# A change to a kernel

A Trainium2 kernel in Tile. Each change is traced through the code before it is run; then its result is given, and at the end why.

## The inputs

From the reference program:

~~~python
D_MODEL = 1024
BATCH = 1
SEQ = 2048
DEPTH = 1
D_MIX = D_MODEL
D_ATTN = D_MIX // 2
HEAD_DIM = 64
N_HEADS = D_ATTN // HEAD_DIM
N_KV_HEADS = 2
Q_PER_KV = N_HEADS // N_KV_HEADS
D_KV = N_KV_HEADS * HEAD_DIM
WINDOW = 128
BLOCK = 128
D_SSM = D_MIX - D_ATTN
SSM_GROUP = 16
N_SSM_GROUPS = D_SSM // SSM_GROUP
STATE = 64
D_IN = D_ATTN + 2 * D_KV + D_SSM
N_EXPERTS = 32
TOP_K = 4
D_FF = D_MODEL
SWIGLU_LIMIT = 7.0
SWIGLU_ALPHA = 1.702
EPS = 1e-6
NEG_INF = -1e30
kernel_name = "hybrid_swa_s5_moe_adaln_block"
~~~

The reference program's inputs, by name, type and shape:

~~~text
x: float32 [1, 2048, 1024]
c: float32 [1, 1024]
w_ada: float32 [1, 1024, 6144]
b_ada: float32 [1, 6144]
norm_mix: float32 [1, 1024]
w_in: float32 [1, 1024, 1280]
b_in: float32 [1, 1280]
q_norm: float32 [1, 64]
k_norm: float32 [1, 64]
sinks: float32 [1, 8]
lam_re: float32 [1, 32, 64]
lam_im: float32 [1, 32, 64]
log_dt: float32 [1, 32]
b_re: float32 [1, 32, 64, 16]
b_im: float32 [1, 32, 64, 16]
c_re: float32 [1, 32, 16, 64]
c_im: float32 [1, 32, 16, 64]
d_skip: float32 [1, 512]
w_glu: float32 [1, 512, 512]
b_glu: float32 [1, 512]
attn_out_norm: float32 [1, 512]
ssm_out_norm: float32 [1, 512]
w_out: float32 [1, 1024, 1024]
norm_ffn: float32 [1, 1024]
w_router: float32 [1, 1024, 32]
b_router: float32 [1, 32]
w_gate_up: float32 [1, 32, 1024, 2048]
b_gate_up: float32 [1, 32, 2048]
w_down: float32 [1, 32, 1024, 1024]
b_down: float32 [1, 32, 1024]
~~~

## The kernel

This version passes the check below. Parts that the changes do not touch are left out, as marked.

~~~python
import math
from contextlib import ExitStack
import numpy as np
import concourse.bass as bass
import concourse.tile as tile
from concourse import mybir
from concourse.bass import ds
from concourse._compat import with_exitstack
F32 = mybir.dt.float32
F16 = mybir.dt.float16
I32 = mybir.dt.int32
U32 = mybir.dt.uint32
AF = mybir.ActivationFunctionType
OP = mybir.AluOpType
AX = mybir.AxisListType
PSUM = bass.MemoryType.PSUM
T = 2048
D = 1024
NT = T // 128
KD = D // 128
HQ, HKV, DH = 8, 2, 64
DQ, DKV, DU = 512, 128, 512
DIN = DQ + 2 * DKV + DU
NG, GH, NS = 32, 16, 64
NP = NG // 2
LC = 8
NC = 128
HALF = T // 2
E = 32
FF = 1024
EPS = 1e-6
SW = 64.0
PASS = ((0, 0), (0, 1), (1, 0))
# ... lines 34 to 42 stand in the diff
    V, A, G, PE = nc.vector, nc.scalar, nc.gpsimd, nc.tensor
    rawp = ctx.enter_context(tc.tile_pool(name="eraw", bufs=1, reuse_waits="tile"))
    wp = ctx.enter_context(tc.tile_pool(name="ew", bufs=1, reuse_waits="tile"))
# ... lines 46 to 61 stand in the diff
            if kind == "g":
                nc.sync.dma_start(raw.rearrange("p (k f) -> p k f", k=8),
                                  wgu[ds(expert[e], 1)].rearrange("o (k p) f -> p (o k) f", p=128)[:, :, j * 256:(j + 1) * 256])
            else:
                nc.sync.dma_start(raw.rearrange("p (k f) -> p k f", k=2),
                                  wdn[ds(expert[e], 1)].rearrange("o (k p) f -> p (o k) f", p=128)[:, 2 * j:2 * j + 2, :])
    def piece(st):
        _, kind, j = st
        raw = RAW[pos[st] % NRAW]
        if kind == "g":
# ... lines 72 to 88 stand in the diff
    yield
    for j in range(4):
        high((0, "g", j))
        low((0, "g", j))
        yield
    while "go" not in ready:
        yield
    xp = ctx.enter_context(tc.tile_pool(name="ex", bufs=1, reuse_waits="tile"))
    xT = [xp.tile([128, 8, 512], F16, name=f"xT{i}") for i in range(2)]
    wp2 = ctx.enter_context(tc.tile_pool(name="ew2", bufs=1, reuse_waits="tile"))
    wk = ctx.enter_context(tc.tile_pool(name="ewk", bufs=2, reuse_waits="tile"))
    ps = ctx.enter_context(tc.tile_pool(name="eps", bufs=2, space=PSUM, reuse_waits="tile"))
    psl = ctx.enter_context(tc.tile_pool(name="epl", bufs=1, space=PSUM, reuse_waits="tile"))
    GU += [wp2.tile([128, 8, 2, 256], F16, name=f"gu{j}") for j in range(4, 8)]
    WD = [wp2.tile([128, 2, 2, 1024], F16, name=f"wd{j}") for j in range(4)]
    g2b, ut = ready["g2b"], ready["ut"]
# ... lines 105 to 338 stand in the diff
    dbg = dbg or {}
    u_d = nc.dram_tensor("u_scratch", [T, DU], F32, kind="Internal").ap()
    at_d = nc.dram_tensor("attn_scratch", [T, 2 * DQ], F16, kind="Internal").ap()
    h2s = nc.dram_tensor("h2_scratch", [T, 2 * D], F16, kind="Internal").ap()
    tbl = nc.dram_tensor("slot_scratch", [E * T, 2], I32, kind="Internal").ap()
    bgd = nc.dram_tensor("bias_scratch", [E, 128, 16], F32, kind="Internal").ap()
    kp = ctx.enter_context(tc.tile_pool(name="const", bufs=1))
# ... lines 346 to 352 stand in the diff
        rows["go"] = True
        if not stop:
            for _ in ex:
                pass
@with_exitstack
def mixer(mix: ExitStack, tc, ctx, a, out, u_d, at_d, h2s, tbl, bgd, id16, g2b, mask, rows, ex, dbg, stop):
    nc = tc.nc
    V, A, G, PE = nc.vector, nc.scalar, nc.gpsimd, nc.tensor
    mp = mix.enter_context(tc.tile_pool(name="mconst", bufs=1, side="right"))
    ps = mix.enter_context(tc.tile_pool(name="ps", bufs=8, space=PSUM))
    def bank(dt=F32):
        return ps.tile([128, 512 if dt == F32 else 1024], dt, name="bank")
# ... lines 365 to 367 left out
    jp = mp.tile([128, 128], I32, name="jp")
    G.iota(jp, pattern=[[1, 128]], base=0, channel_multiplier=-1)
    id32 = mp.tile([128, 128], F32, name="id32")
    V.tensor_scalar(id32, jp, 0.0, None, op0=OP.is_equal)
    V.tensor_scalar(id16, jp, 0.0, None, op0=OP.is_equal)
    tri16 = mp.tile([128, 128], F16, name="tri16")
    V.tensor_scalar(tri16, jp, 0.0, None, op0=OP.is_gt)
    ones16 = mp.tile([128, 128], F16, name="ones16")
    V.memset(ones16, 1.0)
    ones32 = mp.tile([128, 128], F32, name="ones32")
    V.memset(ones32, 1.0)
    def newton(pool, m, tag, fill=()):
        n = m.shape[1]
        v, y, t = (pool.tile([128, n], F32, name=tag + s) for s in "vyt")
        def other():
            if fill:
                fill.pop(0)()
        V.tensor_scalar(v, m, EPS, None, op0=OP.add)
        other()
        V.tensor_scalar(t.bitcast(I32), v.bitcast(I32), 1, None, op0=OP.logical_shift_right)
        V.tensor_scalar(v, v, -0.5, None, op0=OP.mult)
        V.tensor_scalar(y.bitcast(I32), t.bitcast(I32), -1.0, float(0x5F3759DF), op0=OP.mult, op1=OP.add)
        other()
        for _ in range(3):
            if n == 1:
                V.scalar_tensor_tensor(t, y, v, y, op0=OP.mult, op1=OP.mult)
            else:
                V.tensor_tensor(t, y, y, op=OP.mult)
                other()
                V.tensor_tensor(t, t, v, op=OP.mult)
            other()
            V.scalar_tensor_tensor(y, t, 1.5, y, op0=OP.add, op1=OP.mult)
            other()
        return y
    def bcast_load(dst, src_row, n, q=None):
        (q or nc.scalar).dma_start(dst, col_ap(src_row, 0, [[0, 128], [1, n]]))
# ... lines 404 to 412 left out
    RC = tp.tile([128, NP, 129], F32, name="RC")
    RS = tp.tile([128, NP, 129], F32, name="RS")
    rho = tp.tile([128, NP], F32, name="rho")
    TTf = tp.tile([128, NP * 2 * LC * GH], F32, name="TT")
    TT = TTf.rearrange("q (p j t h) -> q p j t h", j=2, t=LC, h=GH)
# ... lines 418 to 434 left out
    pq0 = prep.enter_context(tc.tile_pool(name="prep", bufs=1, side="right"))
    def nt(name, *shape):
        return q.tile([128, *(shape or (NP,))], F32, name=name)
    st = [dict() for _ in range(NT)]
# ... lines 439 to 452 left out
    cts = [pq0.tile([128, 2, 64], F32, name=f"ct{i}") for i in range(4)]
    B0, B1 = (q.tile([128, NP, GH], F32, name=n_, bufs=2) for n_ in ("Fr", "Fi"))
    load_x(0)
    def small_loads():
# ... lines 457 to 460 left out
        for r0, src, n in ((16, a["b_in"], 10), (0, a["norm_ffn"], 8), (8, a["attn_out_norm"], 4), (12, a["ssm_out_norm"], 4)):
# ... lines 462 to 465 left out
        for dst, src, n in ((gq, a["q_norm"], DH), (gkb, a["k_norm"], DH), (snk, a["sinks"], HQ)):
            bcast_load(dst, src, n, nc.sync)
            yield
        for i, ct in enumerate(cts):
# ... lines 470 to 494 left out
    def across(dst_of, src, n):
        for c0 in range(0, n, 512):
            c1 = min(n, c0 + 512)
# ... lines 498 to 500 left out
    def from_cols(dst, c0, n):
        for b in range(0, n, 4):
            m = min(4, n - b)
            dg = pq0.tile([128, 512], F32, name="dg")
# ... lines 505 to 541 left out
    MAGIC = 12582912.0
# ... lines 543 to 587 left out
        G.tensor_tensor(t1, lr, dt, op=OP.mult)
        two, p = expm1_parts(t1, "eb")
        em1, mag = nt("em1"), nt("mag")
        G.tensor_tensor(em1, two, p, op=OP.mult)
        G.tensor_scalar(t1, two, -1.0, None, op0=OP.add)
        G.tensor_tensor(em1, em1, t1, op=OP.add)
        times_e(mag, two, p)
        th = nt("th")
        G.tensor_tensor(th, li, dt, op=OP.mult)
        G.tensor_scalar(t1, th, 1.0 / (2 * math.pi), MAGIC, op0=OP.mult, op1=OP.add)
        G.tensor_scalar(t1, t1, MAGIC, None, op0=OP.subtract)
        mul_add(th, t1, -6.28125, th)
        mul_add(th, t1, -(2 * math.pi - 6.28125), th)
        G.tensor_scalar(th, th, 0.125, None, op0=OP.mult)
        G.tensor_tensor(t2, th, th, op=OP.mult)
# ... lines 603 to 608 left out
        G.tensor_tensor(sn, sn, th, op=OP.mult)
        series(vv, (132.0, 90.0, 56.0, 30.0, 12.0))
        G.tensor_tensor(vv, vv, t2, op=OP.mult)
        G.tensor_scalar(vv, vv, 0.5, None, op0=OP.mult)
        for _ in range(3):
# ... lines 614 to 618 left out
        G.tensor_tensor(t1, em1, vv, op=OP.mult)
        G.tensor_tensor(lb1, em1, t1, op=OP.subtract)
        G.tensor_tensor(lb1, lb1, vv, op=OP.subtract)
        G.tensor_tensor(lbi, mag, sn, op=OP.mult)
        rd = nt("rd")
        G.tensor_tensor(t1, lr, lr, op=OP.mult)
        G.tensor_tensor(rd, li, li, op=OP.mult)
        G.tensor_tensor(rd, rd, t1, op=OP.add)
        G.tensor_tensor(t1, mag, mag, op=OP.mult)
        G.tensor_tensor(t1, t1, t1, op=OP.mult)
        G.tensor_tensor(rho, t1, t1, op=OP.mult)
# ... lines 630 to 650 left out
        G.tensor_tensor(t1, lb1, lr, op=OP.mult)
        G.tensor_tensor(t3, lbi, li, op=OP.mult)
        G.tensor_tensor(t1, t1, t3, op=OP.add)
        G.tensor_tensor(cr, t1, rd, op=OP.mult)
        G.tensor_tensor(t1, lbi, lr, op=OP.mult)
        G.tensor_tensor(t3, lb1, li, op=OP.mult)
        G.tensor_tensor(t1, t1, t3, op=OP.subtract)
        G.tensor_tensor(ci, t1, rd, op=OP.mult)
# ... lines 659 to 661 left out
        for i, ct in enumerate(cts):
# ... lines 663 to 672 left out
    def b_matrices():
# ... lines 674 to 676 left out
        G.tensor_tensor(x1, B0, crb, op=OP.mult)
        G.tensor_tensor(x2, B1, cib, op=OP.mult)
        G.tensor_tensor(Br, x1, x2, op=OP.subtract)
        G.tensor_tensor(x1, B1, crb, op=OP.mult)
        G.tensor_tensor(x2, B0, cib, op=OP.mult)
        G.tensor_tensor(Bi, x1, x2, op=OP.add)
# ... lines 683 to 687 left out
        def products(b, Fr, Fi, CB):
            pk = bank()
            for i in range(NBT):
                p_ = b * NBT + i
                pf = bank()
                for r, Fx in enumerate((Fr, Fi)):
                    fx = Fx[:, i].rearrange("q t h -> q (t h)")
                    PE.transpose(pf[:, r * 128:r * 128 + 128], fx, id32)
                    PE.matmul(pk[:, i * 32:i * 32 + 32], fx, CB[:, i, r].rearrange("q j h -> q (j h)"),
                              start=r == 0, stop=r == 1)
                A.activation(FT[:, p_].rearrange("q r n -> q (r n)"), pf[:, :256], AF.Copy)
            A.activation(Kt[:, b * NBT:b * NBT + NBT].rearrange("q p j h -> q (p j h)"), pk[:, :NBT * 32], AF.Copy)
        behind = None
        for b in range(NP // NBT):
# ... lines 702 to 704 left out
            CB = CBs[b % 2]
# ... lines 706 to 723 left out
            behind = b, Fr, Fi, CB
# ... lines 725 to 728 left out
        for _ in range(3):
# ... lines 730 to 784 left out
        for q_, src in enumerate((xh, xl)):
# ... lines 786 to 796 left out
        for _ in g:
# ... lines 798 to 808 left out
    for n, _ in enumerate(af):
# ... lines 810 to 821 left out
    for _ in small:
# ... lines 823 to 828 left out
    for n, _ in enumerate(load_win()):
# ... lines 830 to 836 left out
    ap_ = aph.enter_context(tc.tile_pool(name="ap", bufs=1, side="right", reuse_waits="tile"))
# ... lines 838 to 858 left out
        A.activation(sq, qk, AF.Square, scale=1 / 8.0)
# ... lines 860 to 865 left out
    def proj_u(i):
        p = proj(i, 768, 1280)
        ut = ap_.tile([128, DU], F32, name="ut")
# ... lines 869 to 922 left out
        V.tensor_tensor(es, snk, nb, op=OP.add)
# ... lines 924 to 939 left out
        V.tensor_tensor(den, den, es, op=OP.add)
# ... lines 941 to 1012 left out
    NB = 4
# ... lines 1014 to 1017 left out
    def toeplitz():
# ... lines 1019 to 1021 left out
        G.tensor_tensor(kt, kt, dv, op=OP.add)
        shi, sh = x4[2][:, 512:864], xl.bitcast(F32)[:, :352]
        G.iota(shi.bitcast(I32), pattern=[[1, 352]], base=-112, channel_multiplier=-1)
        V.tensor_scalar(sh, shi.bitcast(I32), 0.0, None, op0=OP.is_equal)
        yield
        for t in range(LC):
# ... lines 1028 to 1030 left out
            dst, src = TT[:, :, :, t, :].rearrange("q p j h -> q (p j) h"), px.rearrange("q (g h) -> q g h", h=GH)
# ... lines 1032 to 1047 left out
    for _ in range(8):
# ... lines 1049 to 1116 left out
        for _ in range(n):
# ... lines 1118 to 1158 left out
    sw = tabs.enter_context(tc.tile_pool(name="sw", bufs=2, side="right", reuse_waits="tile"))
    us.append(sw.tile([128, D], F32, name="u3", bufs=1))
    carry = [sw.tile([128, NP], F32, name=f"carry{q_}", bufs=1) for q_ in range(2)]
    bcast_load(bgl, a["b_glu"], DU, nc.sync)
    def mod_row(dst, i, h, new):
        dg = new()
# ... lines 1165 to 1180 left out
        G.tensor_tensor(w, w, g1b, op=OP.mult)
# ... lines 1182 to 1208 left out
    def weights():
        g1, g2 = ([mod_row(d, i, h, wst) for h in range(2)] for d, i in ((g1b, 0), (g2b, 3)))
# ... lines 1211 to 1213 left out
        while queue or active:
            for it in list(active):
                if next(it, 0) == 0:
                    active.remove(it)
            if queue:
                active.append(queue.pop(0))
                next(active[-1])
            yield
        nc.sync.dma_start(bgd.rearrange("e p c -> p e c"), bgu.rearrange("p e j q -> p e (j q)"))
    wts = weights()
    def s_in(n):
        b = n % (NP // NB)
        U = sb[n]["U"]
        pv_ = [bank(), bank()]
# ... lines 1228 to 1234 left out
        c1, s1 = RC[:, pb_, 1:129], RS[:, pb_, 1:129]
        v3 = [x_.rearrange("p (a c) -> p a c", a=NB) for x_ in pv_]
        sb[n]["m"] = m = [sw.tile([128, NB, NC + 1], F32, name="W", bufs=2)[:, :, 1:] if i % 2 else sw.tile(sh3, F32, name=f"m{i}", bufs=1) for i in range(4)]
        V.tensor_tensor(m[0], v3[0], c1, op=OP.mult)
        V.tensor_tensor(m[2], v3[0], s1, op=OP.mult)
        V.tensor_tensor(m[1], v3[1], s1, op=OP.mult)
        V.tensor_tensor(m[3], v3[1], c1, op=OP.mult)
        G.tensor_tensor(m[0], m[0], m[1], op=OP.add)
        G.tensor_tensor(m[2], m[3], m[2], op=OP.subtract)
# ... lines 1244 to 1255 left out
    def s_rot(n):
        hf, b = divmod(n, NP // NB)
        pb_ = slice(b * NB, b * NB + NB)
        Z = sb[n]["Z"]
        sb[n]["X"] = X = [sw.tile([128, NB, NC + 1], F32, name=f"X{i}") for i in range(2)]
        W = sw.tile([128, NB, NC + 1], F32, name="W", bufs=2), Z[1]
        c0, s0 = RC[:, pb_, :], RS[:, pb_, :]
        V.tensor_tensor(X[0], Z[0], c0, op=OP.mult)
        V.tensor_tensor(W[0], Z[1], s0, op=OP.mult)
        V.tensor_tensor(X[1], Z[0], s0, op=OP.mult)
        V.tensor_tensor(W[1], Z[1], c0, op=OP.mult)
        G.tensor_tensor(X[0], X[0], W[0], op=OP.subtract)
        G.tensor_tensor(X[1], X[1], W[1], op=OP.add)
        if hf == 0:
            for i in range(2):
                G.tensor_copy(carry[i][:, pb_], X[i][:, :, NC])
    def s_out(n):
        hf, b = divmod(n, NP // NB)
        U, X = sb[n]["U"], sb[n]["X"]
        po = [bank(), bank()]
        for i in range(NB):
            for j in range(2):
                PE.matmul(po[j][:, i * 128:i * 128 + 128], U[:, i, j], TT[:, b * NB + i, j].rearrange("q t h -> q (t h)"),
                          start=True, stop=False)
            for r in range(2):
                for j in range(2):
                    js = slice(j * 64, j * 64 + 64)
                    PE.matmul(po[j][:, i * 128:i * 128 + 128], X[r][js, i, :NC],
                              GT[js, b * NB + i, r].rearrange("q t h -> q (t h)"), start=False, stop=r == 1)
        yv = yb[hf][:, :, b * 128:b * 128 + 128].rearrange("p t (i j h) -> p i j t h", j=2, h=GH)
        for j in range(2):
            A.activation(yv[:, :, j], po[j].rearrange("p (i t h) -> p i t h", i=NB, h=GH), AF.Copy)
# ... lines 1288 to 1302 left out
    for _ in wts:
# ... lines 1304 to 1307 left out
    tabs.close()
    if stop == "S":
        return
    oc = mix.enter_context(tc.tile_pool(name="oconst", side="right", reuse_waits="tile", bufs=1))
    ow = mix.enter_context(tc.tile_pool(name="ow", side="right", reuse_waits="tile", bufs=2))
    rt = mix.enter_context(tc.tile_pool(name="route", side="right", reuse_waits="tile", bufs=2))
    sh2b, A2b = (oc.tile([128, D], F32, name=n_) for n_ in ("sh2b", "A2b"))
    wr32 = oc.tile([128, KD, E], F32, name="wr32")
    wrx = oc.tile([128, KD, 2, E], F16, name="wrx")
    brb = oc.tile([128, E], F32, name="brb")
    bd3 = oc.tile([96, D], F16, name="bd3")
# ... lines 1319 to 1325 stand in the diff
    def late_constants():
        rows_ = [mod_row(dst, i + 1, h, lambda: ow.tile([128, D], F32, name="x2", bufs=5)) for i, dst in enumerate((sh2b, A2b)) for h in range(2)]
        next(rows_[0])
        yield
        for r0, r1 in zip(rows_, rows_[1:] + [iter(())]):
            next(r1, None)
            run(r0)
            yield
        nc.sync.dma_start(wr32, a["w_router"][0].rearrange("(k p) e -> p k e", p=128))
        bcast_load(brb, a["b_router"], E, nc.sync)
        bd = ow.tile([128, D], F32, name="h2", bufs=1)[:96]
        for i in range(3):
            nc.sync.dma_start(bd[i * 32:i * 32 + 32, :], a["b_down"][0])
        G.tensor_tensor(bd, bd, g2b[:96], op=OP.mult)
        yield
        A.activation(wrx[:, :, 0], wr32, AF.Copy, scale=SW)
        V.scalar_tensor_tensor(wrx[:, :, 1], wr32, SW, wrx[:, :, 0], op0=OP.mult, op1=OP.subtract)
        A.activation(bd3, bd, AF.Copy, scale=SW)
        V.scalar_tensor_tensor(bd3[32:64], bd[32:64], SW, bd3[32:64], op0=OP.mult, op1=OP.subtract)
        yield
        G.iota(io32, pattern=[[1, E]], base=0, channel_multiplier=0, allow_small_or_imprecise_dtypes=True)
        G.iota(tok, pattern=[[HALF, 2], [1, LC]], base=0, channel_multiplier=LC)
        pi_ = oc.tile([128, 1], I32, name="pi")
        pj_ = oc.tile([128, 1], I32, name="pj")
        G.iota(pi_, pattern=[[0, 1]], base=0, channel_multiplier=1)
        V.tensor_scalar(pj_, pi_, 3, None, op0=OP.bitwise_and)
        V.tensor_scalar(pi_, pi_, 2, None, op0=OP.logical_shift_right)
        V.tensor_scalar(uj[:, 0:1], pj_, -64.0, None, op0=OP.mult)
        V.tensor_scalar(uj[:, 1:2], pj_, 0.0, None, op0=OP.is_equal)
# ... lines 1355 to 1361 stand in the diff
        return ap.rearrange("(h c t) d -> h t c d", h=2, t=LC)[hf, t]
    x_v, out_v = a["x"][0], out[0]
    def transpose_hl(src, n, name, eng, bufs=2):
        d = ow.tile([128, 2, n, 128], F16, name=name, bufs=bufs)
        per = 8 // n
        for q0 in range(0, 2, per):
            p = bank(F16)
            for q_ in range(q0, q0 + per):
                for k in range(n):
                    o = ((q_ - q0) * n + k) * 128
                    PE.transpose(p[:, o:o + 128], src[:, q_, k * 128:k * 128 + 128], id16)
            dv = d[:, q0:q0 + per].rearrange("p q k t -> p (q k t)")
            if eng[q0] == "a":
                A.activation(dv, p[:, :per * n * 128], AF.Copy)
# ... lines 1376 to 1378 left out
    ot = [dict() for _ in range(NT)]
# ... lines 1380 to 1385 left out
    def gelu(i):
# ... lines 1387 to 1390 left out
        V.tensor_scalar(g1, g1, 0.044715, 1.0, op0=OP.mult, op1=OP.add)
        V.tensor_tensor(g1, g1, y, op=OP.mult)
        yield
        A.activation(g1, g1, AF.Sigmoid, scale=2.0 * math.sqrt(2.0 / math.pi))
        yield
        ot[i]["z"] = z = ow.tile([128, DU], F32, name="z", bufs=3)
        V.tensor_tensor(z, g1, y, op=OP.mult)
        ot[i]["zs"] = zs = ow.tile([128, 2, DU], F16, name="zs")
        A.activation(zs[:, 0], z, AF.Copy)
        yield
        V.tensor_tensor(zs[:, 1], z, zs[:, 0], op=OP.subtract)
    def out_half(i, k0, src, hs=range(2)):
        for h in hs:
            for k in range(4):
                for xq, wq in PASS:
                    first, last = k0 + k == 0 and (xq, wq) == PASS[0], k0 + k == 7 and (xq, wq) == PASS[2]
                    PE.matmul(ot[i]["po"][h], src[:, xq, k], woh[wq][:, k0 + k, h * 512:h * 512 + 512], start=first, stop=last)
    def glu(i, ms):
        p = bank()
        n = 0
        for k in range(4):
            for xq, wq in PASS:
                PE.matmul(p, ot[i]["zT"][:, xq, k], wgh[wq][:, k], start=n == 0, stop=n == 11)
                n += 1
        g2 = ow.tile([128, DU], F32, name="g2", bufs=1)
        V.scalar_tensor_tensor(g2, p, 1 / SW, bgl, op0=OP.mult, op1=OP.add)
        A.activation(g2, g2, AF.Sigmoid)
        yield
        V.tensor_tensor(ot[i]["z"], ot[i]["z"], g2, op=OP.mult)
        A.activation(g2, ot[i]["z"], AF.Square, scale=1 / math.sqrt(DU), accum_out=ms)
    def split_m(i, rz):
        ot[i]["ms"] = m = ow.tile([128, 2, DU], F16, name="ms")
        A.activation(m[:, 0], ot[i]["z"], AF.Copy, scale=rz)
        V.scalar_tensor_tensor(m[:, 1], ot[i]["z"], rz, m[:, 0], op0=OP.mult, op1=OP.subtract)
    def residual(i):
        ot[i]["x2"] = x2 = ow.tile([128, D], F32, name="x2", bufs=5)
        for h in range(2):
            hs = slice(h * 512, h * 512 + 512)
            V.scalar_tensor_tensor(x2[:, hs], ot[i]["po"][h], 1 / SW, ot[i]["x"][:, hs], op0=OP.mult, op1=OP.add)
    def square_r(i, ms):
        A.activation(ot[i]["x"], ot[i]["x2"], AF.Square, scale=1 / 32.0, accum_out=ms)
# ... lines 1432 to 1436 left out
    def split_h(i):
        h2 = ot[i]["h2"]
        ot[i]["hs"] = hs_ = ow.tile([128, 2, D], F16, name="hs")
        A.activation(hs_[:, 0], h2, AF.Copy)
        V.tensor_tensor(hs_[:, 1], h2, hs_[:, 0], op=OP.subtract)
        nc.sync.dma_start(rows_of(h2s, *divmod(i, LC)), hs_.rearrange("p q d -> p (q d)"))
        if "h2" in dbg:
            nc.sync.dma_start(rows_of(dbg["h2"], *divmod(i, LC)), h2)
    RB = 2
    lgx = {}
    def logits(i):
        g, b = divmod(i, RB)
        if b == 0:
            lgx[g] = rt.tile([128, RB, 2 * E], F32, name="lgx")
        p = bank()
# ... lines 1452 to 1454 left out
        A.activation(lgx[g][:, b], p[:, 0:64], AF.Copy)
    rs_ = [dict() for _ in range(NT // RB)]
    scat = []
    sh4 = [128, RB, 4, E]
    def choose(g):
        i0 = g * RB
        r = rs_[g]
        lg = rt.tile([128, RB, E], F32, name="lg")
        V.tensor_tensor(lg, lgx[g][:, :, 0:E], lgx[g][:, :, E:], op=OP.add)
        V.scalar_tensor_tensor(lg, lg, 1 / SW, brb[:, None, :].to_broadcast([128, RB, E]), op0=OP.mult, op1=OP.add)
# ... lines 1465 to 1467 left out
        m8 = rt.tile([128, RB, 8], F32, name="m8")
        ix = rt.tile([128, RB, 8], U32, name="ix")
# ... lines 1470 to 1475 left out
        A.activation(en_, ew, AF.Sigmoid, scale=-1.0)
# ... lines 1477 to 1479 left out
        r["oh"] = oh = rt.tile(sh4, F32, name="oh")
        V.tensor_tensor(oh, io32[:, None, None, :].to_broadcast(sh4), ixf[:, :, :, None].to_broadcast(sh4), op=OP.is_equal)
        M = rt.tile([128, RB, E], F32, name="M")
        V.tensor_reduce(M, oh.rearrange("p b k e -> p b e k"), axis=AX.X, op=OP.add)
        r["M"] = M16 = rt.tile([128, RB, E], F16, name="M16")
        V.tensor_copy(M16, M)
        V.reciprocal(en_, en_)
        V.tensor_tensor(ew, ew, en_, op=OP.mult)
        es = rt.tile([128, RB], F32, name="esum")
        V.tensor_reduce(es, ew, axis=AX.X, op=OP.add)
# ... lines 1490 to 1494 left out
        V.tensor_tensor(ohp, r["oh"], r["ew"][:, :, :, None].to_broadcast(sh4), op=OP.mult)
# ... lines 1496 to 1501 left out
    def place(g):
# ... lines 1503 to 1508 left out
        pos = rt.tile([128, RB, E], F32, name="pos")
# ... lines 1510 to 1513 left out
        V.tensor_tensor(ohp, r["oh"], pos[:, :, None, :].to_broadcast(sh4), op=OP.mult)
        sl = rt.tile([128, RB, 4], F32, name="sl")
        V.tensor_reduce(sl, ohp, axis=AX.X, op=OP.add)
# ... lines 1517 to 1532 left out
    def start_rows(i, name="o2", bufs=1):
# ... lines 1534 to 1544 left out
        for h in range(2):
            hs = slice(h * 512, h * 512 + 512)
# ... lines 1547 to 1559 left out
    for i in range(-1, NT):
# ... lines 1561 to 1565 left out
        if have(i + 1):
            ot[i + 1]["zT"] = transpose_hl(ot[i + 1]["zs"], 4, "zT", "aa")
            ot[i + 1]["aT"] = transpose_hl(ot[i + 1]["at"], 4, "aTo", "va")
# ... lines 1569 to 1571 left out
        if have(i):
            ot[i]["po"] = [bank(), bank()]
            out_half(i, 0, ot[i]["aT"])
# ... lines 1575 to 1593 left out
        if have(i - 2):
            ot[i - 2]["hT"] = transpose_hl(ot[i - 2]["hs"], 8, "hT", "aa", bufs=1)
# ... lines 1596 to 1629 left out
    ot[a_]["hT"] = transpose_hl(ot[a_]["hs"], 8, "hT", "aa", bufs=1)
# ... lines 1631 to 1637 left out
    ot[b_]["hT"] = transpose_hl(ot[b_]["hs"], 8, "hT", "aa", bufs=1)
# ... lines 1639 to 1650 left out
    col = lambda n_: rt.tile([128, 1], F32, name="u" + n_, bufs=1)
    b4 = rt.tile([128, E, 4], F32, name="b4", bufs=1)
    V.tensor_copy(b4, base[:, :, None].to_broadcast([128, E, 4]))
    p = bank()
    PE.matmul(p[:, 0:1], b4.rearrange("p e j -> p (e j)"), id32[:, 0:1], start=True, stop=True)
    n, m, s_, nj, va, row = (col(n_) for n_ in ("n", "m", "s", "nj", "va", "row"))
    V.tensor_copy(n, p[:, 0:1])
    c8 = rt.tile([128, 8], F32, name="c8", bufs=1)
    V.tensor_scalar(c8[:, 0:4], io32[:, 0:4], 512.0, n, op0=OP.mult, op1=OP.is_lt)
    V.tensor_reduce(m, c8[:, 0:4], axis=AX.X, op=OP.add)
    V.tensor_scalar(m, m, 1.0, 64.0, op0=OP.max, op1=OP.mult)
    V.tensor_scalar(c8, io32[:, 0:8], m, n, op0=OP.mult, op1=OP.is_lt)
    V.tensor_reduce(s_, c8, axis=AX.X, op=OP.add)
    V.scalar_tensor_tensor(nj, s_, uj[:, 0:1], n, op0=OP.mult, op1=OP.add)
    V.tensor_scalar(va, nj, 0.0, uj[:, 1:2], op0=OP.is_gt, op1=OP.max)
    va16 = rt.tile([128, 1], F16, name="va16", bufs=1)
# ... lines 1667 to 1688 stand in the diff
    step(ex)
_INS = ['x', 'c', 'w_ada', 'b_ada', 'norm_mix', 'w_in', 'b_in', 'q_norm', 'k_norm', 'sinks', 'lam_re', 'lam_im', 'log_dt',
        'b_re', 'b_im', 'c_re', 'c_im', 'd_skip', 'w_glu', 'b_glu', 'attn_out_norm', 'ssm_out_norm', 'w_out', 'norm_ffn',
        'w_router', 'b_router', 'w_gate_up', 'b_gate_up', 'w_down', 'b_down']
def kernel(**inputs):
    import concourse.bacc as _bacc
    import concourse.tile as _tile
    from concourse.bass_utils import run_bass_kernel_spmd as _run
    nc = _bacc.Bacc("TRN2", target_bir_lowering=False, num_devices=1)
    arrays, args = {}, {}
# ... lines 1699 to 1702 left out
    out = nc.dram_tensor("out_0_dram", (1, T, D), F32, kind="ExternalOutput").ap()
# ... lines 1704 to 1707 left out
~~~

## The check

Each version is built for the chip and then run in the instruction-level simulator with its race detector on. The run must end, and the outputs must be finite and agree with the reference within bounds. A version can fail by a data race, a semaphore race, a deadlock, NaN or inf, wrong values, a read of memory that it has not written, or a refusal by the build. The simulator fills memory that was never written with NaN and refuses most reads of bytes that still belong to an earlier tile. Tile gives a tile its slot at its first write; tiles of one tag take their slots in the order in which the code first writes them, while other ready work may be reordered; a deadlock over slots is found when the kernel is built. The race detector takes semaphore waits and drains, with what follows from them, as order. Queue order serves between TensorE's matmuls and transposes, except in the row-tile case below; on another engine it does not order a compute instruction's write after an earlier compute instruction's read, whatever the distance. It also counts as data races, when nothing orders them, two engines on one PSUM bank and 32-partition quadrant, reads included; two matmuls from different row tiles of one tiling mode into one bank and quadrant; and two Pool instructions in which different Q7 cores both read or both write the same 16 partitions, the cores being counted from each operand's start partition. A wait on an engine's compute instruction covers its earlier compute instructions. Most reads of SBUF or PSUM bytes last written under another tensor's name are refused, padding included.

## Change 1, to the kernel above

~~~diff
--- before.py
+++ after.py
@@ -34,9 +34,9 @@
 def col_ap(src, off, ap):
     return bass.AP(tensor=src.tensor, offset=src.offset + off, ap=ap)
 NRAW = 4
-AHEAD = 2
 UB = 4
 NUNIT = 48
+UC = 3
 GRAIN = 16
 def experts(ctx, tc, h2s, tbl, bgd, wgu, wdn, ready, out, id16):
     nc = tc.nc
@@ -46,16 +46,14 @@
     RAW = [rawp.tile([128, 2048], F32, name=f"raw{i}") for i in range(NRAW)]
     GU = [wp.tile([128, 8, 2, 256], F16, name=f"gu{j}") for j in range(4)]
     out2 = out.rearrange("t (h d) -> (t h) d", h=2)
-    steps = [(0, "g", j) for j in range(4)]
-    for e in range(UB + 1):
-        steps += [(e, "g", j) for j in range(4, 8)] + [(e, "d", j) for j in range(4)] + [(e + 1, "g", j) for j in range(4)]
+    steps = []
+    for e in range(UB + 2):
+        steps += [(e, "g", j) for j in range(8)] + [(e, "d", j) for j in range(4)]
     pos = {s: i for i, s in enumerate(steps)}
     issued = [0]
-    limit = [NRAW]
     expert = {}
     def issue_to(i):
-        i = min(i, limit[0])
-        while issued[0] < min(i, len(steps)):
+        while issued[0] < i:
             e, kind, j = steps[issued[0]]
             raw = RAW[issued[0] % NRAW]
             issued[0] += 1
@@ -72,17 +70,14 @@
             return raw.rearrange("p (k f) -> p k f", k=8), GU[j][:, :, 0], GU[j][:, :, 1]
         return raw.rearrange("p (k f) -> p k f", k=2), WD[j][:, :, 0], WD[j][:, :, 1]
     def high(st):
-        if st in pos:
-            v, hi, lo = piece(st)
-            A.activation(hi, v, AF.Copy, scale=SW)
+        v, hi, lo = piece(st)
+        A.activation(hi, v, AF.Copy, scale=SW)
     def low(st):
-        if st in pos:
-            v, hi, lo = piece(st)
-            V.scalar_tensor_tensor(lo, v, SW, hi, op0=OP.mult, op1=OP.subtract)
-            issue_to(pos[st] + NRAW + 1)
+        v, hi, lo = piece(st)
+        V.scalar_tensor_tensor(lo, v, SW, hi, op0=OP.mult, op1=OP.subtract)
+        issue_to(pos[st] + NRAW + 1)
     xg = [wp.tile([128, 2048], F16, name=f"xg{t}") for t in range(2)]
     expert[0] = 0
-    limit[0] = 4 + AHEAD
     issue_to(NRAW)
     for t in range(2):
         G.memset(xg[t], 0.0)
@@ -105,234 +100,173 @@
     idx = [xp.tile([128, 4, 2], I32, name=f"idx{i}") for i in range(2)]
     bias = [xp.tile([128, 8, 2], F32, name=f"bias{i}") for i in range(2)]
     hx = xp.tile([128, 2], I32, name="hx")
-    lidx = xp.tile([128, 2, 2], I32, name="lidx")
+    lidx = xp.tile([128, 1], I32, name="lidx")
     pbit = xp.tile([128, 1], F32, name="pbit")
     pbiti = xp.tile([128, 1], I32, name="pbiti")
-    xg.append(xp.tile([128, 2048], F16, name="xg2"))
+    xg += [xp.tile([128, 2048], F16, name=f"xg{t}") for t in (2, 3)]
     aT = [xp.tile([128, 8, 512], F16, name=f"aT{i}") for i in range(2)]
-    orowL = xp.tile([128, 2, 512], F32, name="orowL")
-    g2L, g2h = (xp.tile([128, 512], F32, name=n_) for n_ in ("g2L", "g2h"))
+    g2h = xp.tile([128, 512], F32, name="g2h")
     spacer = xp.tile([1, 1], F32, name="spacer")
-    pyL = [psl.tile([128, 512], F32, name=f"pyL{h}") for h in range(2)]
     def table(k, e, row):
-        A.dma_start(idx[k], tbl[ds(row, 512)].rearrange("(t p) c -> p t c", p=128))
-        A.dma_start(bias[k].rearrange("p j q -> p (j q)"), bgd[ds(e, 1)].rearrange("o p c -> p (o c)"))
-    def get(dst, src, ix, n):
-        return G.indirect_dma_start(out=dst, out_offset=None, in_=src, in_offset=bass.IndirectOffsetOnAxis(ap=ix, axis=0),
-                                    bounds_check=n - 1, oob_is_err=False)
+        G.dma_start(idx[k], tbl[ds(row, 512)].rearrange("(t p) c -> p t c", p=128))
+        G.dma_start(bias[k].rearrange("p j q -> p (j q)"), bgd[ds(e, 1)].rearrange("o p c -> p (o c)"))
+    def gather(ix, t):
+        G.indirect_dma_start(out=xg[t], out_offset=None, in_=h2s, in_offset=bass.IndirectOffsetOnAxis(ap=ix[:, t, 0:1], axis=0),
+                             bounds_check=T - 1, oob_is_err=False)
+    puts = []
     def put(dst, src, ix, n):
-        return G.indirect_dma_start(out=dst, out_offset=bass.IndirectOffsetOnAxis(ap=ix, axis=0), in_=src, in_offset=None,
-                                    bounds_check=n - 1, oob_is_err=False)
-    def gather(ix, t):
-        get(xg[t % 3], h2s, ix[:, t, 0:1], T)
+        y = G.indirect_dma_start(out=dst, out_offset=bass.IndirectOffsetOnAxis(ap=ix, axis=0), in_=src, in_offset=None,
+                                 bounds_check=n - 1, oob_is_err=False, compute_op=OP.add)
+        for o in puts:
+            tc.declare_no_dep(y.ins, o.ins, reason="other rows")
+        puts.append(y)
     def transp(t):
         for q in range(2):
             p = ps.tile([128, 8, 128], F16, name="py")
             for k in range(8):
-                PE.transpose(p[:, k], xg[t % 3][:, q * 1024 + k * 128:q * 1024 + (k + 1) * 128], id16)
+                PE.transpose(p[:, k], xg[t][:, q * 1024 + k * 128:q * 1024 + (k + 1) * 128], id16)
             A.activation(xT[q][:, :, t * 128:(t + 1) * 128], p, AF.Copy)
-    def evac_last():
-        for h in range(2):
-            yt = wk.tile([128, 512], F32, name="yt")
-            V.scalar_tensor_tensor(yt, pyL[h], lidx[:, h, 1:2].bitcast(F32), g2L if h == 0 else g2b[:, 512:], op0=OP.mult, op1=OP.mult)
-            V.tensor_tensor(orowL[:, h], orowL[:, h], yt, op=OP.add)
-        for h in range(2):
-            G.memset(spacer, 0.0)
-            put(out2, orowL[:, h], lidx[:, h, 0:1], 2 * T)
-    def last_rows(ix, t, half):
-        if half:
-            G.tensor_scalar(lidx[:, 0, 0:1], hx[:, 0:1], 2.0, None, op0=OP.mult)
-            G.tensor_tensor(lidx[:, 0, 0:1], lidx[:, 0, 0:1], pbiti, op=OP.add)
-            G.tensor_copy(lidx[:, 0, 1:2], hx[:, 1:2])
-            G.memset(lidx[:, 1, 0:1], 2 * T)
-            G.memset(lidx[:, 1, 1:2], 0)
-            G.tensor_copy(g2L, g2h)
-        else:
-            for h in range(2):
-                G.tensor_scalar(lidx[:, h, 0:1], ix[:, t, 0:1], 2.0, float(h), op0=OP.mult, op1=OP.add)
-                G.tensor_copy(lidx[:, h, 1:2], ix[:, t, 1:2])
-            G.tensor_copy(g2L, g2b[:, 0:512])
-        for h in range(1 if half else 2):
-            G.memset(spacer, 0.0)
-            rows.append(get(orowL[:, h], out2, lidx[:, h, 0:1], 2 * T))
-    rows, puts = [], []
-    def no_dep(x, others):
-        for y in others:
-            tc.declare_no_dep(x.ins, y.ins, reason="other rows")
-    def gate_up(ix, bs, N, TT, half, todo, prefetch):
-        orow = {}
-        behind = []
+    def unit(k, W, nxt):
+        ix, bs = idx[k % 2], bias[k % 2]
+        TT = (W + 127) // 128
+        half = 0 < W % 128 <= 64
+        big = k % 2 == 0
+        todo = ([(k, "g", j) for j in range(4, 8)] if big else []) + [(k, "d", j) for j in range(4)] + [(k + 1, "g", j) for j in range(8 if big else 4)]
+        plan = [2, 1, 1, 1, 1, 1, 1, 1, 1, 6] if big else [1, 0, 1, 0, 1, 0, 1, 0, 1, 3]
+        ahead = [0]
+        def highs(n):
+            while ahead[0] < min(n, len(todo)):
+                high(todo[ahead[0]])
+                ahead[0] += 1
+        done = [0]
+        def lows(n):
+            for _ in range(n):
+                low(todo[done[0]])
+                done[0] += 1
+                highs(done[0] + 1)
         junk = wk.tile([128, 1], F32, name="junk")
         A.activation(junk, pbit, AF.Sigmoid)
-        def early():
-            for st in todo[:AHEAD]:
-                high(st)
-            for st in todo[:AHEAD]:
-                low(st)
-            high(todo[AHEAD])
-        if TT == 1:
-            early()
         def products(p, j, q, c0, c1):
             n = 0
-            for k in range(8):
+            for kk in range(8):
                 for wq, xq in PASS:
-                    PE.matmul(p[:, c0:c1], GU[j][:, k, wq, q::2], xT[xq][:, k, c0:c1], start=n == 0, stop=n == 23)
+                    PE.matmul(p[:, c0:c1], GU[j][:, kk, wq, q::2], xT[xq][:, kk, c0:c1], start=n == 0, stop=n == 23)
                     n += 1
+        behind = []
         for j in range(8):
             pp = [ps.tile([128, 512], F32, name=n_) for n_ in ("pg", "pu")]
-            if j == 0 and TT > 1:
+            if j == 0:
                 for t in range(TT):
                     if t + 1 < TT:
-                        if t < 2 and t + 2 < TT:
-                            gather(ix, t + 2)
                         transp(t + 1)
-                    if t == 0:
-                        early()
+                    highs(min(t + 1, plan[0]))
                     for q in range(2):
-                        products(pp[q], 0, q, t * 128, min(N, t * 128 + 128))
+                        products(pp[q], 0, q, t * 128, min(W, t * 128 + 128))
+                highs(plan[0] + 1)
+                lows(plan[0])
             else:
                 for q in range(2):
-                    products(pp[q], j, q, 0, N)
+                    products(pp[q], j, q, 0, W)
             g, u = (wk.tile([128, 512], F32, name=n_) for n_ in "gu")
             s = wk.tile([128, 512], F32, name="s", bufs=1)
-            V.tensor_scalar(g[:, :N], pp[0][:, :N], bs[:, j, 0:1], 7 * SW, op0=OP.add, op1=OP.min)
-            A.activation(s[:, :N], g[:, :N], AF.Sigmoid, scale=1.702 / SW)
-            V.tensor_scalar(u[:, :N], pp[1][:, :N], bs[:, j, 1:2], 8 * SW, op0=OP.add, op1=OP.min)
-            if j == 1:
-                evac_last()
+            V.tensor_scalar(g[:, :W], pp[0][:, :W], bs[:, j, 0:1], 7 * SW, op0=OP.add, op1=OP.min)
+            A.activation(s[:, :W], g[:, :W], AF.Sigmoid, scale=1.702 / SW)
+            V.tensor_scalar(u[:, :W], pp[1][:, :W], bs[:, j, 1:2], 8 * SW, op0=OP.add, op1=OP.min)
             for f in behind:
                 f()
-            if j:
-                low(todo[j + AHEAD - 1])
-                high(todo[j + AHEAD])
-            V.tensor_tensor(g[:, :N], g[:, :N], s[:, :N], op=OP.mult)
-            V.scalar_tensor_tensor(u[:, :N], u[:, :N], -6 * SW, g[:, :N], op0=OP.max, op1=OP.mult)
-            A.activation(aT[0][:, j, :N], u[:, :N], AF.Copy, scale=1 / SW / SW)
-            behind = [lambda u=u, j=j: V.scalar_tensor_tensor(aT[1][:, j, :N], u[:, :N], 1 / SW / SW, aT[0][:, j, :N],
+            lows(plan[1 + j])
+            V.tensor_tensor(g[:, :W], g[:, :W], s[:, :W], op=OP.mult)
+            V.scalar_tensor_tensor(u[:, :W], u[:, :W], -6 * SW, g[:, :W], op0=OP.max, op1=OP.mult)
+            A.activation(aT[0][:, j, :W], u[:, :W], AF.Copy, scale=1 / SW / SW)
+            behind = [lambda u=u, j=j: V.scalar_tensor_tensor(aT[1][:, j, :W], u[:, :W], 1 / SW / SW, aT[0][:, j, :W],
                                                               op0=OP.mult, op1=OP.subtract)]
             if j == 1:
-                prefetch(0)
+                table((k + 1) % 2, *nxt)
                 if half:
                     for h in range(2):
                         A.dma_start(hx[h * 64:h * 64 + 64], ix[0:64, TT - 1])
             if j == 2:
-                for t in range(min(TT - 1, 2)):
-                    orow[t] = wk.tile([128, 1024], F32, name="orow")
-                    rows.append(get(orow[t], out, ix[:, t, 0:1], T))
-                last_rows(ix, TT - 1, half)
-            if j == 3:
-                prefetch(1)
+                for t in range(4):
+                    gather(idx[(k + 1) % 2], t)
+                if half:
+                    G.tensor_scalar(lidx, hx[:, 0:1], 2.0, None, op0=OP.mult)
+                    G.tensor_tensor(lidx, lidx, pbiti, op=OP.add)
         for f in behind:
             f()
-        return orow
-    def down(ix, N, TT, half, orow, todo, prefetch):
-        def some(a, b):
-            for i in range(7 + AHEAD + a, 7 + AHEAD + b):
-                low(todo[i])
-                if i + 1 < len(todo):
-                    high(todo[i + 1])
-        rest = 5 - AHEAD
+        rest = plan[9]
         for t in range(TT):
             last = t == TT - 1
-            py = pyL if last else [ps.tile([128, 512], F32, name="py" if t % 2 == 0 else ("pg", "pu")[h]) for h in range(2)]
-            M = min(128, N - t * 128)
-            def mm(h, k):
+            py = ([psl.tile([128, 512], F32, name=f"pyL{h}") for h in range(2)] if last else
+                  [ps.tile([128, 512], F32, name="py" if t % 2 == 0 else ("pg", "pu")[h]) for h in range(2)])
+            M = min(128, W - t * 128)
+            def mm(h, kk):
                 for i, (aq, wq) in enumerate(PASS):
-                    PE.matmul(py[h][:M], aT[aq][:, k, t * 128:t * 128 + M], WD[k // 2][:, k % 2, wq, h * 512:(h + 1) * 512],
-                              start=k == 0 and i == 0, stop=k == 7 and i == 2)
+                    PE.matmul(py[h][:M], aT[aq][:, kk, t * 128:t * 128 + M], WD[kk // 2][:, kk % 2, wq, h * 512:(h + 1) * 512],
+                              start=kk == 0 and i == 0, stop=kk == 7 and i == 2)
+            lows(rest * (t + 1) // TT - rest * t // TT)
             if last and half:
-                order = [[(h, k) for h in range(2)] for k in range(8)]
-            elif t == 0:
-                order = [[(h, k)] for k in range(8) for h in range(2)]
-            else:
-                order = [[(h, k)] for h in range(2) for k in range(8)]
-            a, b = rest * t // TT, rest * (t + 1) // TT
-            some(a, (a + b) // 2 if last else b)
-            for i, o in enumerate(order):
-                if i == len(order) // 2 and last:
-                    prefetch(2)
-                if len(o) == 1:
-                    mm(*o[0])
-                else:
-                    k = o[0][1]
+                for kk in range(8):
+                    if kk == 4:
+                        transp(0)
                     for i, (aq, wq) in enumerate(PASS):
                         for h in range(2):
-                            PE.matmul(py[0][h * 64:h * 64 + M], aT[aq][:, k, t * 128:t * 128 + M],
-                                      WD[k // 2][:, k % 2, wq, h * 512:(h + 1) * 512], start=k == 0 and i == 0, stop=k == 7 and i == 2)
-            if last:
-                some((a + b) // 2, b)
+                            PE.matmul(py[0][h * 64:h * 64 + M], aT[aq][:, kk, t * 128:t * 128 + M],
+                                      WD[kk // 2][:, kk % 2, wq, h * 512:(h + 1) * 512], start=kk == 0 and i == 0, stop=kk == 7 and i == 2)
             else:
-                yts = []
-                for h in range(2):
-                    yts.append(wk.tile([128, 512], F32, name="yt"))
-                    V.scalar_tensor_tensor(yts[h], py[h], ix[:, t, 1:2].bitcast(F32), g2b[:, h * 512:h * 512 + 512], op0=OP.mult, op1=OP.mult)
+                order = [(h, kk) for kk in range(8) for h in range(2)] if t == 0 else [(h, kk) for h in range(2) for kk in range(8)]
+                for i, o in enumerate(order):
+                    if i == 8 and last:
+                        transp(0)
+                    mm(*o)
+            yo = wk.tile([128, 1024], F32, name="yo")
+            if last and half:
+                V.scalar_tensor_tensor(yo[:, :512], py[0], hx[:, 1:2].bitcast(F32), g2h, op0=OP.mult, op1=OP.mult)
+                put(out2, yo[:, :512], lidx, 2 * T)
+            else:
                 for h in range(2):
                     hs = slice(h * 512, h * 512 + 512)
-                    V.tensor_tensor(orow[t][:, hs], orow[t][:, hs], yts[h], op=OP.add)
-                y = put(out, orow[t], ix[:, t, 0:1], T)
-                no_dep(y, rows)
-                no_dep(y, puts)
-                puts.append(y)
-                if t + 2 < TT - 1:
-                    G.memset(spacer, 0.0)
-                    orow[t + 2] = wk.tile([128, 1024], F32, name="orow")
-                    x = get(orow[t + 2], out, ix[:, t + 2, 0:1], T)
-                    no_dep(x, puts)
-                    rows.append(x)
-        rows.clear()
+                    V.scalar_tensor_tensor(yo[:, hs], py[h], ix[:, t, 1:2].bitcast(F32), g2b[:, hs], op0=OP.mult, op1=OP.mult)
+                put(out, yo, ix[:, t, 0:1], T)
         puts.clear()
-    def unit(k, N, nxt):
-        ix, bs = idx[k % 2], bias[k % 2]
-        TT = (N + 127) // 128
-        half = N - (TT - 1) * 128 <= 64
-        def prefetch(i):
-            if i == 0:
-                table((k + 1) % 2, *nxt)
-            elif i == 1:
-                for t in range(2):
-                    gather(idx[(k + 1) % 2], t)
-            else:
-                transp(0)
-        todo = [(k, "g", j) for j in range(4, 8)] + [(k, "d", j) for j in range(4)] + [(k + 1, "g", j) for j in range(4)]
-        orow = gate_up(ix, bs, N, TT, half, todo, prefetch)
-        down(ix, N, TT, half, orow, todo, prefetch)
-    SP, ACT = mybir.EngineType.SP, mybir.EngineType.Activation
+        assert done[0] == len(todo)
+    SP, POOL = mybir.EngineType.SP, mybir.EngineType.Pool
     def value(i, c, top, engines):
-        return nc.values_load(ut[0:1, ds(i * 4 + c, 1)], engines=engines, min_val=0, max_val=top)
+        return nc.values_load(ut[0:1, ds(i * UC + c, 1)], engines=engines, min_val=0, max_val=top)
     G.iota(pbit, pattern=[[0, 1]], base=0, channel_multiplier=1, allow_small_or_imprecise_dtypes=True)
     G.tensor_scalar(pbit, pbit, 64.0, None, op0=OP.is_ge)
     G.tensor_copy(pbiti, pbit)
     table(0, 0, 0)
-    for t in range(2):
+    for t in (2, 3):
+        G.memset(xg[t], 0.0)
+    for t in range(4):
         gather(idx[0], t)
-    G.memset(xg[2], 0.0)
-    for o in [orowL] + [wk.tile([128, 1024], F32, name="orow") for _ in range(2)]:
-        G.memset(o, 0.0)
     for h in range(2):
         A.activation(g2h[h * 64:h * 64 + 64], g2b[h * 64:h * 64 + 64, h * 512:h * 512 + 512], AF.Copy)
-    G.memset(lidx, 2 * T)
-    G.tensor_copy(g2L, g2b[:, 0:512])
+    G.memset(hx, 0)
     for h in range(2):
-        V.memset(pyL[h], 0.0)
+        for n_ in ("pg", "pu"):
+            V.memset(ps.tile([128, 512], F32, name=n_), 0.0)
+        V.memset(psl.tile([128, 512], F32, name=f"pyL{h}"), 0.0)
     transp(0)
-    n = nc.values_load(ut[0:1, 4 * (NUNIT + 1):], min_val=1, max_val=NUNIT // UB)
-    with tc.For_i(0, n) as it:
+    n = nc.values_load(ut[0:1, UC * (NUNIT + 1):], min_val=1, max_val=NUNIT // UB)
+    with tc.For_i(0, n, iteration_sync="staggered") as it:
         expert.clear()
+        c_ = value(it * UB, 0, 512 // GRAIN, mybir.ALL_ENGINES)
         for k in range(UB):
             i = it * UB + k
-            c_ = value(i, 0, 512 // GRAIN, mybir.ALL_ENGINES)
+            cn = value(i + 1, 0, 512 // GRAIN, mybir.ALL_ENGINES) if k + 1 < UB else None
             expert[k] = value(i, 1, E - 1, [SP])
             expert[k + 1] = value(i + 1, 1, E - 1, [SP])
-            nxt = value(i + 1, 1, E - 1, [ACT]), value(i + 1, 2, (E - 1) * T + 1536, [ACT])
-            mark = pos[(k, "g", 4)] + AHEAD
-            for c in tc.Switch(c_, 512 // GRAIN + 1):
+            nxt = value(i + 1, 1, E - 1, [POOL]), value(i + 1, 2, (E - 1) * T + 1536, [POOL])
+            mark = pos[(k, "g", 4) if k % 2 == 0 else (k, "d", 0)] + NRAW
+            for c in tc.Switch(c_, 512 // GRAIN + 1, hint=f"u{k}" if k else None):
                 if c:
                     issued[0] = mark
-                    limit[0] = mark + 12
-                    issue_to(pos[(k, "g", 4)] + NRAW)
+                    if cn is not None:
+                        tc.switch_hint({e: cn for e in mybir.ALL_ENGINES}, 512 // GRAIN + 1, label=f"u{k + 1}")
                     unit(k, c * GRAIN, nxt)
-                    assert issued[0] == mark + 12
-    evac_last()
+            issued[0] = mark + (16 if k % 2 == 0 else 8)
+            c_ = cn
 @with_exitstack
 def hybrid_block_kernel(ctx: ExitStack, tc: tile.TileContext, a, out, dbg=None, stop=None):
     nc = tc.nc
@@ -346,7 +280,7 @@
     id16 = kp.tile([128, 128], F16, name="id16")
     g2b = kp.tile([128, D], F32, name="g2b")
     mask = kp.tile([128, 2, 128], F32, name="mask")
-    rows = dict(g2b=g2b, ut=mask[0:1].rearrange("p b k -> p (b k)").bitcast(I32)[:, :4 * NUNIT + 5])
+    rows = dict(g2b=g2b, ut=mask[0:1].rearrange("p b k -> p (b k)").bitcast(I32)[:, :UC * (NUNIT + 1) + 1])
     ex = experts(ctx, tc, h2s, tbl, bgd, a["w_gate_up"][0], a["w_down"][0], rows, out.rearrange("o t d -> (o t) d"), id16)
     with tc.manual_schedule():
         mixer(tc, ctx, a, out, u_d, at_d, h2s, tbl, bgd, id16, g2b, mask, rows, ex, dbg, stop)
@@ -1319,7 +1253,7 @@
     io32 = oc.tile([128, E], F32, name="io32")
     tok = oc.tile([128, NT], I32, name="tok")
     ut = rows["ut"]
-    uj = oc.tile([128, 5 + NUNIT + 1], F32, name="uj")
+    uj = oc.tile([128, 6 + NUNIT + 1], F32, name="uj")
     ct = oc.tile([1, 1], F32, name="ct")
     base = oc.tile([128, E], F32, name="base")
     spacer = oc.tile([1, 1], F32, name="spc")
@@ -1355,7 +1289,10 @@
         V.tensor_scalar(uj[:, 2:3], pj_, 64.0, None, op0=OP.mult)
         V.tensor_scalar(uj[:, 3:4], pi_, float(T), None, op0=OP.mult)
         V.tensor_scalar(uj[:, 4:5], pi_, 0.0, None, op0=OP.add)
-        G.iota(uj[:, 5:], pattern=[[1, NUNIT + 1]], base=0, channel_multiplier=0, allow_small_or_imprecise_dtypes=True)
+        G.iota(uj[:, 5:6], pattern=[[0, 1]], base=0, channel_multiplier=1, allow_small_or_imprecise_dtypes=True)
+        V.tensor_scalar(pj_.bitcast(F32), uj[:, 5:6], 0.0, -200000.0, op0=OP.is_equal, op1=OP.mult)
+        V.tensor_tensor(uj[:, 5:6], uj[:, 5:6], pj_.bitcast(F32), op=OP.add)
+        G.iota(uj[:, 6:], pattern=[[1, NUNIT + 1]], base=0, channel_multiplier=0, allow_small_or_imprecise_dtypes=True)
         V.memset(base, 0.0)
         yield
     def rows_of(ap, hf, t):
@@ -1667,22 +1604,33 @@
     V.tensor_copy(va16, va)
     V.scalar_tensor_tensor(row, s_, uj[:, 2:3], uj[:, 3:4], op0=OP.mult, op1=OP.add)
     V.scalar_tensor_tensor(nj, s_, 64.0, nj, op0=OP.mult, op1=OP.min)
+    V.tensor_scalar(nj, nj, 1.0, None, op0=OP.max)
+    key, rank = col("k"), col("r")
+    V.scalar_tensor_tensor(key, nj, 256.0, uj[:, 5:6], op0=OP.mult, op1=OP.add)
+    V.scalar_tensor_tensor(key, va, -1000000.0, key, op0=OP.mult, op1=OP.add)
+    dg = rt.tile([128, 128], F32, name="udg", bufs=1)
+    V.tensor_scalar(dg, id32, key, None, op0=OP.mult)
+    p = bank()
+    PE.matmul(p[:, 0:128], ones32, dg, start=True, stop=True)
+    PE.matmul(p[:, 128:129], ones16, va16, start=True, stop=True)
     V.tensor_scalar(nj, nj, GRAIN / 2 - 0.5, 1.0 / GRAIN, op0=OP.add, op1=OP.mult)
     V.tensor_scalar(nj, nj, MAGIC, None, op0=OP.add)
-    V.tensor_scalar(nj, nj, MAGIC, 1.0, op0=OP.subtract, op1=OP.max)
-    p = bank()
-    PE.matmul(p[:, 0:1], tri16, va16, start=True, stop=True)
-    PE.matmul(p[0:1, 8:9], va16, ones16[:, 0:1], start=True, stop=True)
+    V.tensor_scalar(nj, nj, MAGIC, None, op0=OP.subtract)
+    V.tensor_scalar(dg, p[:, 0:128], key, None, op0=OP.is_lt)
+    V.tensor_reduce(rank, dg, axis=AX.X, op=OP.add)
+    V.tensor_tensor(m, p[:, 128:129], rank, op=OP.subtract)
+    V.tensor_scalar(ct[0:1], p[0:1, 128:129], UB / 2 - 0.5, 1.0 / UB, op0=OP.add, op1=OP.mult)
+    V.tensor_scalar(rank, rank, 2.0, -1.0, op0=OP.mult, op1=OP.add)
+    V.scalar_tensor_tensor(m, m, 2.0, rank, op0=OP.mult, op1=OP.min)
+    V.tensor_scalar(m, m, 0.0, None, op0=OP.max)
     oh = rt.tile([128, NUNIT + 1], F32, name="uoh", bufs=1)
-    V.tensor_copy(m, p[:, 0:1])
-    V.tensor_scalar(oh, uj[:, 5:], m, va, op0=OP.is_equal, op1=OP.mult)
-    V.tensor_scalar(ct[0:1], p[0:1, 8:9], UB / 2 - 0.5, 1.0 / UB, op0=OP.add, op1=OP.mult)
+    V.tensor_scalar(oh, uj[:, 6:], m, va, op0=OP.is_equal, op1=OP.mult)
     V.tensor_scalar(ct, ct, MAGIC, None, op0=OP.add)
-    V.tensor_scalar(ut[0:1, 4 * (NUNIT + 1):], ct, MAGIC, None, op0=OP.subtract)
+    V.tensor_scalar(ut[0:1, UC * (NUNIT + 1):], ct, MAGIC, None, op0=OP.subtract)
     p = bank()
     for i, v in enumerate((nj, uj[:, 4:5], row)):
         PE.matmul(p[0:1, i * 64:i * 64 + NUNIT + 1], v, oh, start=True, stop=True)
-        V.tensor_copy(ut[0:1, i:i + 4 * NUNIT + 1:4], p[0:1, i * 64:i * 64 + NUNIT + 1])
+        V.tensor_copy(ut[0:1, i:i + UC * NUNIT + 1:UC], p[0:1, i * 64:i * 64 + NUNIT + 1])
     for g in sr:
         run(g)
     step(ex)
~~~

### Trace

1. Hunks in order.
- Constants: `AHEAD` goes, `UC = 3` arrives (stride of the unit table `ut`).
- `steps`: 12 per expert, g0..g7 then d0..d3, for `UB + 2` experts; `limit` goes.
- `high`/`low`: the `in pos` guard goes.
- Expert body: four `xg` tiles, `table` moves to the Pool queue, `put` gains `compute_op=OP.add` and `declare_no_dep`, `evac_last`, `orow` and `get` go, `pyL` becomes a per-unit `psl` tile, `todo`/`plan` alternate big and small, the loop becomes staggered, with switch hints.
- `rows["ut"]`: width `UC * 49 + 1` = 148 words.
- `uj`: one more column.
- Iotas: `uj[:, 5:6]` is a tie key, the unit numbers move to `uj[:, 6:]`.
- Table build: `key`, `dg`, `rank`, two matmuls into one `bank()`, new slot number `m`.

2. DMA stream counts. pos(e,g,j) = 12e+j, pos(e,d,j) = 12e+8+j. The prologue issues 0..3, and lows on 0..3 issue up to 8. For k=0, mark = 4+4 = 8, matching. Big `todo` has 4+4+8 = 16 entries at positions 4..19; the last low issues to 24 = mark+16. For k=1, mark = 20+4 = 24; `todo` covers 20..27 and issues to 32. For k=2, mark = 28+4 = 32, ending at 48. For k=3, mark = 44+4 = 48, `todo` covers 44..51 and issues to 56, which is (4,g,7). `expert[4]` exists. At the wrap, (4,g,4) = 52 sits in RAW 0, and (0,g,4) = 4 also sits in RAW 0. In k=0 the highest issued step is 23 = (1,d,3), so only `expert[0]` and `expert[1]` are needed. The counts agree.

3. `lows` counts. Big: `lows(plan[0])` = 2, then plan[1..8] = 8, then rest 6, giving 16. Small: 1, then plan[1..8] = 0,1,0,1,0,1,0,1 = 4, then rest 3, giving 8. Both meet the assert.

4. Does any `high` overwrite `GU[j]` before this unit's products read it? Big: after j=0, done = 2 and highs reach index 2 (g6). At the end of j, done = 3+j and highs cover index 3+j. Index 8 is (k+1,g,0), issued at j=5, after products 0. Index 10 (GU[2]) comes at j=7 at the earliest. During rest, GU up to 7 are rewritten after all products. g4..g7 lows finish at done = 4, j=1, ahead of their use. WD lows finish at done = 8, j=5, before the down matmuls. Small: WD lows finish at done = 4, j=5, and (k+1,g,0) is highed then. No early overwrite appears.

5. Empty slots (c = 0) skip the unit and its prefetch. Slot assignment: `m = max(min(2*(V-rank), 2*rank-1), 0)`. For V=5: ranks 0..4 give 0, 1, 3, 4, 2. For V=4: 0, 1, 3, 2. Slots 0..V-1 are filled with no gap, so empty slots lie only at the tail. Valid keys lie near -1e6, exact in fp32, and partition 0 gets a further -200000, so expert 0 row 0 is rank 0 as the prologue assumes. `nj` is clamped to at least 1 before rounding: (1+7.5)/16 = 0.53 rounds to 1. The table is a permutation.

6. PSUM banks. Tags py, pg, pu at 2 buffers give 6, pyL0 and pyL1 give 2: 8 banks, as before. With TT=4: t=0 takes both py slots, released by the `yo` reads; `transp(0)` at t=3 takes them again. In the half case `py[1]` is never written and takes no slot. No slot cycle shows.

7. Partly written pyL. `py = [psl.tile([128, 512], F32, name=f"pyL{h}") ...]` is now a fresh tile per unit. The matmul writes `py[h][:M]` with `M = min(128, W - t*128)`. The reader is `V.scalar_tensor_tensor(yo[:, hs], py[h], ...)` over all 128 partitions. For W = 272, TT = 3, half is true, M = 16: partitions 0..15 and 64..79 are written, while `py[0]` is read whole. For W = 240, M = 112 and partitions 112..127 are unwritten. Previously `pyL` was one persistent tile, set by `V.memset(pyL[h], 0.0)`, so every byte was its own. Now the memset goes to a separate tile, `psl.tile(..., name=f"pyL{h}")`, released before the loop. The unwritten partitions therefore hold the bytes of an earlier tile: the prologue's, or that of another Switch case. The check refuses most reads of bytes that still belong to an earlier tile. The base name is equal; whether the simulator treats two tiles of equal name as one owner is not printed. The stated rule goes by tile, so this read is a fault whenever M is neither 128 nor, in the half case, 64.

8. Is such an M met? W is a multiple of 16. With 8192 routed rows over 32 experts, mean count 256, units with one part (s=1) have W = ceil(n/16)*16. Only W%64 = 0 avoids the partial read, one chance in four per unit, over at least 32 units. It is met within the first few units.

9. The prologue memsets on pg/pu: `g`/`u` read only `[:, :W]`, all written by products, and non-last `py` have M=128. They change nothing.

10. Scatter-add. The Trainium skill, "DMA: Bandwidth & Descriptors", ties accumulate to the GpSimd queue, which is used here, and warns that an accumulate beside another access of the same bytes loses data. Within a unit rows are distinct and the edges are waived. Across units `puts.clear()` keeps the edge inside a trip. Across the staggered back edge, unit 3's last put and the next trip's unit 0 first put lie several stages apart; the stage split is not printed. A race there is possible but comes after step 7. `hx` at j=1 reads `ix`, slot k%2, while `table` writes slot (k+1)%2: different tiles.

11. Gathers at j=2 rewrite `xg[0..3]` after `transp(1..TT-1)` at j=0; Tile tracks these persistent tiles. `xg[2]`, `xg[3]` are memset first. Skipped out-of-bound rows keep their own bytes.

12. Table build bank. `p[:, 0:128]` (fp32 matmul) and `p[:, 128:129]` are both single start-and-stop groups; the second clears bits, not data. All readers are VectorE. `pj_.bitcast(F32)` is rewritten on VectorE after its reads under Tile's tracking. SBUF: `xg3` adds 4 KiB, while `orowL`, `g2L`, `yt` (10 KiB) go and `yo` replaces `orow`. Space shrinks.

13. Builder features. `values_load`, `Switch`, `switch_hint` and Pool register DMAs inside a staggered loop depend on builder rules not printed. VectorE two-input ops in the loop start at partition 0 on both inputs, so the quadrant error does not apply.

14. Weighing. Steps 2 to 6 close, and no build refusal follows from the printed lines. The first certain fault is step 7: the whole-tile read of a fresh, partly written pyL tile, on every schedule. The cross-trip accumulate race is only possible and later. The forecast is a refused read of another tile's bytes, with a pass left open if equal names count as one owner.

Verdict before the run: it reads memory that it has not written, or goes out of bounds (chance of passing: 24 in 100).

### Result

The version read memory that it had not written, or went out of bounds.

~~~text
RuntimeError: Attempt to read data for psum tensor pyL0_39773 (id: 1435) accessed memory that's potentially conflicting with
  - pyL0_19865 (line 199, id: 829)
~~~

## Trying a fix

Step 7 found this fault. `pyL0_39773` is the tile read whole after a partial write; `pyL0_19865`, made on line 199, the `py = ([psl.tile(` line, held the bytes: another unit trace's tile. One owner must cover all partitions, as before the change; trimming reads would leave `yo` partly unwritten for `put`.

~~~diff
--- before.py
+++ after.py
@@ -108,4 +108,5 @@
     g2h = xp.tile([128, 512], F32, name="g2h")
     spacer = xp.tile([1, 1], F32, name="spacer")
+    pyL = [psl.tile([128, 512], F32, name=f"pyL{h}") for h in range(2)]
     def table(k, e, row):
         G.dma_start(idx[k], tbl[ds(row, 512)].rearrange("(t p) c -> p t c", p=128))
@@ -197,5 +198,5 @@
         for t in range(TT):
             last = t == TT - 1
-            py = ([psl.tile([128, 512], F32, name=f"pyL{h}") for h in range(2)] if last else
+            py = (pyL if last else
                   [ps.tile([128, 512], F32, name="py" if t % 2 == 0 else ("pg", "pu")[h]) for h in range(2)])
             M = min(128, W - t * 128)
@@ -247,5 +248,5 @@
         for n_ in ("pg", "pu"):
             V.memset(ps.tile([128, 512], F32, name=n_), 0.0)
-        V.memset(psl.tile([128, 512], F32, name=f"pyL{h}"), 0.0)
+        V.memset(pyL[h], 0.0)
     transp(0)
     n = nc.values_load(ut[0:1, UC * (NUNIT + 1):], min_val=1, max_val=NUNIT // UB)
~~~

Both `pyL` tiles are now written in full before the loop and never change owner, so partitions above `M` hold finite old values of the same tile, whose rows `put` likely skips as out of bounds. PSUM stays at 8 banks. The new dependence across the staggered back edge resembles that of `xT` and `aT`. The accumulating puts across trips, never fully run yet, remain the main risk, but a pass is more likely. Chance of passing: 74 in 100.

The patched version passed the check.

The pass confirms that one owner for each `pyL` closes the refusal; it was not run on a chip. The old rows are still read, and with `bufs=1` likely from the same bytes as before, so the patch mainly quiets the check. It takes back only the fresh `pyL` tiles, in each unit and in the prologue; the rest of the change stays. "One owner must cover all partitions" is too strong: trimming the reads, `yo` and the indices of `put` together is another way (not run). That `put` skips those rows guesses at the left-out `tbl` fill. No other place to mend shows.

## Why change 1 failed

The deciding rule comes from the check: most reads of bytes that still belong to an earlier tile are refused, and the run shows that equal base names do not make one owner. Before the change one lasting tile for each `h`, set whole by `V.memset(pyL[h], 0.0)`, protected the same whole-tile read. With `bufs=1` a chip likely meets the same leftover bytes either way (not run).

The trace in hindsight. Step 7 decided it, with the right cause. The message settles its doubt over equal names, and its cited line makes the earlier owner another unit's tile, not the prologue's.

False words:
- Step 2, "56, which is (4,g,7)": (4,g,7) is 48+7 = 55, the last step issued; 56 is (4,d,0).
- Step 4, "after j=0, done = 2 and highs reach index 2": `lows(plan[1])` also runs at j=0, giving done = 3 and index 3.
- Step 8, "one part (s=1)": `s_` counts 64-row blocks, 4 for n = 256.

Step 8's odds guessed at the routing counts. Step 10's "several stages apart" has no printed support: unit 3 ends a trip and unit 0 opens the next. Steps 10 and 13 rested on unprinted builder behaviour; the build accepted the loop, and the patched version raised no race in the simulator.

To carry over. When a change replaces one lasting tile by a fresh tile for each use, compare the bytes, partitions and columns alike, that are written into the fresh tile with those that its readers take. A memset on an earlier tile of the same name does not cover the new tile.
